# A change to a kernel

A Trainium2 kernel in raw Bass. Each change is traced through the code before it is run; then its result is given, and at the end why.

## The inputs

From the reference program:

~~~python
D_MODEL = 1024
BATCH = 1
SEQ = 256
DEPTH = 2
HEAD_DIM = 64
ROPE_THETA = 500000.0
ROT_DIM = HEAD_DIM // 4
GRID_W = 64
EPS = 1e-6
NEG_INF = -1e30
QBLK = 128
A_HEADS = 3 * D_MODEL // (4 * HEAD_DIM)
A_WIDTH = A_HEADS * HEAD_DIM
A_PATTERNS = ((128, 1), (512, 4), (2048, 16))
B_GROUP_DIM = 64
B_GROUPS = D_MODEL // (4 * B_GROUP_DIM)
B_WIDTH = B_GROUPS * B_GROUP_DIM
B_CHUNK = 128
EVEN_IN = 3 * A_WIDTH + 2 * B_WIDTH
C_HEADS = D_MODEL // (2 * HEAD_DIM)
C_Q_RANK = D_MODEL // 4
C_KV_RANK = D_MODEL // 8
C_NOPE = HEAD_DIM
C_ROPE = HEAD_DIM // 2
C_V = HEAD_DIM
D_HEADS = D_MODEL // (2 * HEAD_DIM)
D_KV_HEADS = 2
D_GROUP = D_HEADS // D_KV_HEADS
D_THETA = 10000.0
ODD_IN = C_Q_RANK + C_KV_RANK + C_ROPE + (D_HEADS + 2 * D_KV_HEADS) * HEAD_DIM
N_EXPERTS = 16
EC_FACTOR = 2
EXPERT_FF = 512
N_Q_HEADS = 8
N_KV_HEADS = 2
GROUP = N_Q_HEADS // N_KV_HEADS
WINDOW = 128
ATTN_BLOCK = WINDOW
Q_WIDTH = N_Q_HEADS * HEAD_DIM
KV_WIDTH = N_KV_HEADS * HEAD_DIM
def setup_inputs(seed=0):
    out = dict(first_inputs(seed))
    for name, value in second_inputs(seed + 1).items():
        if name != "x":
            out[name + "_2"] = value
    return out
def setup_inputs(seed=0):
    import zlib
    import numpy as np
    out = dict(_drawn_inputs(seed))
    spreads = {}
    factors = {'even_gmlp_norm': 2.966,
     'even_b_spatial': 2.881,
     'odd_cq_norm': 8.0,
     'odd_ckv_norm': 8.0,
     'odd_dq_norm': 8.0,
     'odd_dk_norm': 8.0,
     'norm_ffn1_2': 4.677,
     'norm_mix_2': 3.495,
     'norm_ffn2_2': 5.541,
     'attn_sinks_2': 18.126,
     'conv_ln_g_2': 22.343,
     'conv_ln_b_2': 23.126,
     'gate_a_b_2': 51.319,
     'gate_x_b_2': 33.801,
     'norm_final_2': 22.141,
     'conv_b_b_2': 8.0,
     'lru_conv_b_2': 4.944,
     'rel_bias_2': 3.226}
    for name, (base, spread) in spreads.items():
        noise = np.random.default_rng([zlib.crc32(name.encode()), seed]).standard_normal(out[name].shape)
        drawn = base * np.exp(spread * noise) if base else spread * noise
        out[name] = jnp.asarray(drawn.astype(out[name].dtype))
    for name, factor in factors.items():
        out[name] = (out[name] * factor).astype(out[name].dtype)
    return out
~~~

## The kernel

This version passes the check below. Parts that the changes do not touch are left out, as marked.

~~~python
from contextlib import ExitStack
import concourse.bass as bass
import numpy as np
from concourse import mybir
F32 = mybir.dt.float32
F32R = mybir.dt.float32r
ACT = mybir.ActivationFunctionType
ALU = mybir.AluOpType
AX = mybir.AxisListType
P = 128
T = 256
NT = T // P
D = 1024
KD = D // P
SLOT = 4096
RING = 6
EPS, LN_EPS = 1e-6, 1e-5
OFF = -1e30
E, CAP = 16, 32
GRP = P // CAP
FF = 2816
FT = FF // P
UNITS = 3 * FT
UNIT = SLOT // 4
SPLIT = 4
HD = 64
A_HEADS, C_HEADS, G_HEADS, S_HEADS = 12, 8, 8, 8
C_DIM = 96
KW = 31
LW = 4
STAGES = [("a_in", 6), ("a_out", 2), ("moe0", 3 * E), ("c_in", 3), ("c_up", 1), ("c_out", 2), ("moe1", 3 * E),
          ("ffn0", 17), ("s_in", 4), ("s_out", 2), ("ffn1", 17), ("ffn2", 17), ("r_in", 4), ("r_gate", 1),
          ("r_out", 2), ("ffn3", 17)]
START, N_SLOTS = {}, 0
# ... lines 35 to 37 left out
PARAMS = [("gains", 10 * KD), ("router", 2 * KD * E), ("gmlp", 256), ("wsT", 4 * P), ("bs", 4), ("cgain", 3),
          ("dgain", 640), ("sinks", 8), ("relb", 8), ("convw", 4 * KW), ("convb", 4), ("lng", 512), ("lnb", 512),
          ("rconvw", KD * LW), ("rconvb", KD), ("gab", KD), ("gxb", KD), ("lam", KD)]
CONSTS = [("ident", P), ("flip", P), ("band", 2 * T), ("ropeA", 4 * 16), ("ropeC", 4 * 32), ("ropeD", 4 * 64),
          ("iota", CAP), ("half", 32)]
def columns(parts):
    at, out = 0, {}
    for name, n in parts:
        out[name] = (at, at + n)
        at += n
    return out, at
PCOL, NPARAM = columns(PARAMS)
CCOL, NCONST = columns(CONSTS)
SPAN = 512
def build(nc, stream, params, consts, buckets, final_rows, x_in, out):
    ctx = ExitStack()
    with ctx:
        def sb(name, shape, dt=F32):
            return ctx.enter_context(nc.sbuf_tensor(name, shape, dt))
        def sem(name):
            return ctx.enter_context(nc.semaphore(name))
# ... lines 59 to 62 left out
        hT_base = nc.sbuf_base
        hT = sb("hT", [P, KD, T])
        cat_base = nc.sbuf_base
        cat = sb("cat", [P, NT, D])
# ... lines 67 to 72 left out
        bank = [ctx.enter_context(nc.psum_tensor(f"bank{i}", [P, 512], F32)) for i in range(8)]
        spread = nc.dram_tensor("spread", [8, SPAN], F32)
        def pc(name):
            return par[:, PCOL[name][0]:PCOL[name][1]]
        def cc(name):
            return con[:, CCOL[name][0]:CCOL[name][1]]
        ident, flip = cc("ident"), cc("flip")
        gains = pc("gains").rearrange("p (n k) -> p n k", k=KD)
        W = work
        def region(at, shape):
            n = int(np.prod(shape))
            ap = W[:, at:at + n]
            if len(shape) == 2:
                return ap.rearrange("p (a b) -> p a b", a=shape[0])
            if len(shape) == 3:
                return ap.rearrange("p (a b c) -> p a b c", a=shape[0], b=shape[1])
            return ap
        def part(name, base, at, shape):
            return nc.alloc_sbuf_tensor_at(name, [P] + shape, F32R, offset=base + 4 * at)
        hT_hi = part("hT_hi", hT_base, 0, [KD, T])
        norm_lo, cat_lo = part("norm_lo", cat_base, 0, [KD, T]), part("cat_lo", xn_base, 0, [KD, T])
        act_hi, act_lo = part("act_hi", work_base, 3072, [2, T]), part("act_lo", work_base, 3584, [2, T])
        unit_hi, unit_lo = part("unit_hi", work_base, 5632, [SPLIT, UNIT]), part("unit_lo", work_base, 9728, [SPLIT, UNIT])
        few_hi, few_lo = part("few_hi", cat_base, 0, [2, UNIT]), part("few_lo", work_base, 12312, [2, UNIT])
        TMP = 14848 - 3072
# ... lines 98 to 168 left out
        def ge(eng, s, v):
            if v > 0:
                eng.wait_ge(s, v)
        def slot(n):
            return ring[:, n % RING, :]
        def loaded(eng, n):
            eng.wait_ge(slot_in[n % RING], 16 * (n // RING + 1))
        def used(eng, n):
            eng.wait_ge(slot_used[n % RING], n // RING + 1)
        def release(ins, n):
            ins.then_inc(slot_used[n % RING], 1)
        dve_steps = [0]
        def step(eng, ins):
            ins.then_inc(dve_step, 1)
            dve_steps[0] += 1
            eng.wait_ge(dve_step, dve_steps[0])
        def norm_groups(q):
            groups = []
            for b in range(4):
                pieces = [(xn[:, t, (2 * b + kk) * P:(2 * b + kk + 1) * P], kk * T + t * P, P, P)
                          for kk in range(2) for t in range(NT)]
                outs = [(hT[:, 2 * b + kk, :], (P, kk * T, T), gains[:, q, 2 * b + kk:2 * b + kk + 1])
                        for kk in range(2)]
                groups.append((pieces, outs))
            return groups
        def cat_groups():
            groups = []
            for b in range(4):
                pieces = [(cat[:, t, (2 * b + kk) * P:(2 * b + kk + 1) * P], kk * T + t * P, P, P)
                          for kk in range(2) for t in range(NT)]
                groups.append((pieces, [(hT[:, 2 * b:2 * b + 2, :].rearrange("p a b -> p (a b)"), (P, 0, 512), None)]))
            return groups
        def pair_groups(blocks):
            groups = []
            for i in range(0, len(blocks), 2):
                pieces, outs = [], []
                for kk, (src, rows, dst) in enumerate(blocks[i:i + 2]):
                    pieces += [(src(t), kk * T + t * P, rows, P) for t in range(NT)]
                    outs.append((dst, (rows, kk * T, T), None))
                groups.append((pieces, outs))
            return groups
        uA = region(0, (NT, FF))
        qkA = region(5632, (12, T))
        A_GROUPS = pair_groups([(lambda t, b=b: uA[:, t, b * P:(b + 1) * P], P, qkA[:, b, :]) for b in range(12)])
# ... lines 213 to 276 left out
        TURNS, TURN_AT = [], {}
# ... lines 278 to 284 left out
        SPLIT_TURNS = ("n0", "cat_a", "n2", "cat_c", "n4", "cat_s", "n6", "n7", "n9")
# ... lines 286 to 291 left out
        def turn_pe(pe, name, lo=0, hi=None):
            first, end = TURN_AT[name]
            for g in range(first + lo, end if hi is None else first + hi):
                if g >= 4:
                    pe.wait_ge(*TURN_DONE[g - 4])
                for src, at, rows, cols in TURNS[g][0]:
                    last = nc.tensor.transpose(bank[g % 4][0:rows, at:at + cols], src, ident)
                last.then_inc(turned, 1)
# ... lines 300 to 313 left out
        def split_evac(eng, which, name, j):
# ... lines 315 to 320 left out
            for kk in range(2):
                k = 2 * j + kk
                src, high = bank[g % 4][:, kk * T:(kk + 1) * T], hT_hi[:, k, :]
                gain = None if name.startswith("cat") else gains[:, int(name[1:]), k:k + 1]
                if which == 0:
# ... lines 326 to 332 left out
        def turns_out(eng, name):
            first, end = TURN_AT[name]
            for g in range(max(first, end - 2), end):
                eng.wait_ge(*TURN_DONE[g])
        def gate_unit(f):
            return max(3 * f - 1, 0)
        def up_unit(f):
            return max(3 * f, 1)
        def down_unit(f):
            return min(3 * f + 4, UNITS - 1)
        PASS = 8
        PASS_UNITS = 3 * PASS
        STAGE_UNITS = {"a_in": 24, "a_out": 8, "c_in": 12, "c_out": 8, "ffn0": UNITS, "s_out": 8, "ffn1": UNITS,
                       "ffn2": UNITS, "r_out": 8, "ffn3": UNITS}
        def slot_end(name, u):
            return u % 4 == 3 or u == STAGE_UNITS[name] - 1
        def low_count(name, u):
            return sum(1 for i in range(u + 1) if not slot_end(name, i))
        UNIT_BASE, LOW_BASE = {}, {}
# ... lines 352 to 354 left out
        def raw_unit(name, u):
            return slot(START[name] + u // 4)[:, (u % 4) * UNIT:(u % 4 + 1) * UNIT]
        def depth(name):
            return 2 if name == "r_out" else SPLIT
        def high_buf(name, u):
            return (few_hi if name == "r_out" else unit_hi)[:, u % depth(name), :]
        def low_buf(name, u):
            return (few_lo if name == "r_out" else unit_lo)[:, u % depth(name), :]
        def split_high(act, name, u, it=0):
            n = START[name] + u // 4
            if u % 4 == 0:
                act.wait_ge(slot_in[n % RING], 16 * (n // RING + 1) + 16 * it)
            if u >= depth(name):
                act.wait_ge(unit_used, UNIT_BASE[name] + u - depth(name) + 1 + PASS_UNITS * it)
            nc.scalar.activation(high_buf(name, u), raw_unit(name, u), ACT.Copy).then_inc(hi_done, 1)
        def split_low(v, name, u, it=0):
            n = START[name] + u // 4
            v.wait_ge(hi_done, UNIT_BASE[name] + u + 1 + PASS_UNITS * it)
            low = nc.vector.tensor_tensor(low_buf(name, u), raw_unit(name, u), high_buf(name, u).bitcast(F32),
                                          ALU.subtract)
            low.then_inc(slot_used[n % RING] if slot_end(name, u) else lo_done, 1)
        def high_ready(pe, name, u, it=0):
            pe.wait_ge(hi_done, UNIT_BASE[name] + u + 1 + PASS_UNITS * it)
        def low_ready(pe, name, u, it=0):
            n = START[name] + u // 4
            if slot_end(name, u):
                pe.wait_ge(slot_used[n % RING], n // RING + 1 + it)
            else:
                pe.wait_ge(lo_done, LOW_BASE[name] + low_count(name, u) + (PASS_UNITS - RING) * it)
        PROJ, PROJ_AT = [], {}
        SPLIT_PROJ = {"a_in": "n0", "a_out": "cat_a", "c_in": "n2", "c_out": "cat_c", "s_out": "cat_s", "r_out": None}
        def plain(n, width, last=True):
            w = slot(n).rearrange("p (k n) -> p k n", k=KD)
            return (n, KD, lambda k: w[:, k, 0:width], lambda k, t: hT[:, k, t * P:(t + 1) * P], width, last)
        def up(n, tiles, first, base, stride, width, last):
            return (n, tiles, lambda k: slot(n)[:, base + k * stride:base + k * stride + width],
                    lambda k, t: cT[:, first + k, t * P:(t + 1) * P], width, last)
        def stage(name, items):
            PROJ_AT[name] = (len(PROJ), len(PROJ) + len(items))
            PROJ.extend(items)
# ... lines 395 to 400 left out
        stage("c_up", [up(n, 2, 0, 0, 768, 512, False), up(n, 2, 0, 512, 768, 256, False),
                       up(n, 1, 2, 1536, 0, 512, False), up(n, 1, 2, 2048, 0, 512, True)])
        stage("c_out", [plain(START["c_out"] + c, 512) for c in range(2)])
        n = START["s_in"]
# ... lines 405 to 407 left out
        LAST_ADDS = {PROJ_AT[s][1] - 1 for s in ("a_out", "c_out", "s_out", "r_out")}
        def split_stage(m):
            for name in SPLIT_PROJ:
                first, end = PROJ_AT[name]
                if first <= m < end:
                    return name, m - first
            return None
        def late_up(m):
            return PROJ_AT["c_up"][0] + 2 <= m < PROJ_AT["c_up"][1]
        def proj_bank(m, t):
            return bank[(4 if split_stage(m) or late_up(m) else 0) + 2 * t + m % 2]
        def freed(m, t):
            return sum(1 for i in range(m + 1) if not (i in LAST_ADDS and (t == 1 or split_stage(i)[0] in TAILS)))
# ... lines 421 to 434 left out
        def split_proj_pe(pe, name):
# ... lines 436 to 438 left out
            for m in range(first, end):
# ... lines 440 to 443 left out
                if m in LAST_ADDS and name in TAILS:
                    for t in range(NT):
                        for j in range(4):
# ... lines 447 to 451 left out
                            for kk in range(2):
                                for left, right in ((hT_hi, high), (left_lo, high), (hT_hi, low)):
                                    mm = nc.tensor.matmul(proj_bank(m, t)[:, 0:width],
                                                          left[:, 2 * j + kk, t * P:(t + 1) * P], right[:, kk, 0:width],
                                                          start=(j == 0 and kk == 0 and right is high and left is hT_hi),
                                                          stop=(j == 3 and kk == 1 and right is low),
                                                          skip_group_check=True)
                            if t == 1:
                                mm.then_inc(unit_used, 1)
# ... lines 461 to 463 left out
                for j in range(4):
# ... lines 465 to 470 left out
                    for kk in range(2):
                        for t in range(NT):
                            for left in (hT_hi, left_lo):
                                nc.tensor.matmul(proj_bank(m, t)[:, 0:width], left[:, 2 * j + kk, t * P:(t + 1) * P],
                                                 high[:, kk, 0:width], start=(j == 0 and kk == 0 and left is hT_hi),
                                                 stop=False, skip_group_check=True)
                    low_ready(pe, name, u)
                    for kk in range(2):
                        for t in range(NT):
                            mm = nc.tensor.matmul(proj_bank(m, t)[:, 0:width], hT_hi[:, 2 * j + kk, t * P:(t + 1) * P],
                                                  low[:, kk, 0:width], start=False, stop=(j == 3 and kk == 1),
                                                  skip_group_check=True)
                    mm.then_inc(unit_used, 1)
        def split_proj(eng, which, name, dst=None, midway=None):
# ... lines 485 to 498 left out
        def proj_out(eng, m, t):
            if split_stage(m):
                name, c = split_stage(m)
                eng.wait_ge(unit_used, UNIT_BASE[name] + 4 * c + 4)
            elif t == 1 and PROJ[m][5]:
                used(eng, PROJ[m][0])
            else:
                eng.wait_ge(proj_done[t], sum(1 for i in range(m + 1)
                                              if not (t == 1 and PROJ[i][5]) and split_stage(i) is None))
        def proj_copy_one(eng, m, t, dst):
            proj_out(eng, m, t)
            src = proj_bank(m, t)[:, 0:PROJ[m][4]]
            if t == 0:
                nc.scalar.activation(dst, src, ACT.Copy).then_inc(proj_free[t], 1)
            else:
                nc.vector.tensor_copy(dst, src).then_inc(proj_free[t], 1)
        def proj_copy(eng, name, t, dst):
            first, end = PROJ_AT[name]
            for m in range(first, end):
                proj_copy_one(eng, m, t, dst(m - first))
        def projected(eng, name):
            m = PROJ_AT[name][1] - 1
            eng.wait_ge(proj_free[0], freed(m, 0))
            eng.wait_ge(proj_free[1], freed(m, 1))
        def residual_add(v, name):
            first, end = PROJ_AT[name]
            for m in range(first, end):
                for t in range(NT):
                    early = m == end - 1 and t == 0 and name in TAILS
                    if early:
                        v.wait_ge(tail_done, TAILS.index(name) + 1)
                    else:
                        proj_out(v, m, t)
                    xs = x[:, t, (m - first) * 512:(m - first + 1) * 512]
                    add = nc.vector.tensor_tensor(xs, proj_bank(m, t)[:, :], xs, ALU.add)
                    if early:
                        add.then_inc(x_half, 1)
                    else:
                        add.then_inc(x_ready if m == end - 1 and t == 1 else proj_free[t], 1)
        X_SOURCE = [(x_loaded, 16), (x_ready, 1), (scatter_added, 4), (x_ready, 2), (scatter_added, 8), (x_ready, 3),
                    (x_ready, 4), (x_ready, 5), (x_ready, 6), (x_ready, 7), (x_ready, 8), (x_ready, 9)]
        TAILS = ["a_out", "c_out", "ffn0", "s_out", "ffn1", "ffn2", "ffn3"]
        X_HALF = {1: 1, 3: 2, 6: 3, 7: 4, 8: 5, 9: 6, 11: 7}
        POWERS = {name: i for i, name in enumerate(
            ["n0", "gmlp", "n1", "n2", "latents", "heads", "n3", "f0", "n4", "n5", "ln", "n6", "n7", "n8", "n9", "f1"])}
        SS, MS, RS = 64, 66, 68
        STAGE_AFTER = {"n2": "c_in", "n4": "ffn0", "n6": "ffn1", "n7": "ffn2", "n9": "ffn3"}
        EARLY = 2
        def norm_act(act, p, name=None):
            act.wait_ge(*((x_half, X_HALF[p]) if p in X_HALF else X_SOURCE[p]))
            squares = W[:, D:2 * D]
            nc.scalar.activation(squares, x[:, 0, :], ACT.Square, accum_out=stat[:, SS:SS + 1]).then_inc(sq_done, 1)
            if name in STAGE_AFTER:
                act.wait_ge(*X_SOURCE[p])
                for u in range(EARLY):
                    split_high(act, STAGE_AFTER[name], u)
            if name is not None:
                act.wait_ge(power_out, POWERS[name] + 1)
                nc.scalar.activation(xn[:, 0, :], x[:, 0, :], ACT.Copy, scale=stat[:, RS:RS + 1]).then_inc(xn_done[0], 1)
        def power_pool(pool, name, src, dst, w):
            pool.wait_ge(power_in, POWERS[name] + 1)
            nc.gpsimd.tensor_tensor(stat[:, dst:dst + w], stat[:, src:src + w], cc("half")[:, 0:w],
                                    ALU.pow).then_inc(power_out, 1)
        def norm_root(v, p, name):
            v.wait_ge(*X_SOURCE[p])
            nc.vector.tensor_tensor_reduce(xn[:, 1, :], x[:, 1, :], x[:, 1, :], 1.0, 0.0, ALU.mult, ALU.add,
                                           stat[:, SS + 1:SS + 2]).then_inc(sq_done, 1)
            v.wait_ge(sq_done, 2 * (p + 1))
            nc.vector.tensor_scalar(stat[:, MS:MS + 2], stat[:, SS:SS + 2], 1.0 / D, EPS, ALU.mult,
                                    ALU.add).then_inc(power_in, 1)
            v.wait_ge(power_out, POWERS[name] + 1)
        def norm_dve(v, p, q):
            norm_root(v, p, f"n{q}")
            nc.vector.tensor_scalar(xn[:, 1, :], x[:, 1, :], stat[:, RS + 1:RS + 2], None, ALU.mult).then_inc(xn_done[1], 1)
            if f"n{q}" in STAGE_AFTER:
                for u in range(EARLY):
                    split_low(v, STAGE_AFTER[f"n{q}"], u)
            if f"n{q}" not in SPLIT_TURNS:
                turn_evac(v, 1, f"n{q}")
        def norm_pe(pe, q):
            pe.wait_ge(xn_done[0], q + 1)
            pe.wait_ge(xn_done[1], q + 1)
            turn_pe(pe, f"n{q}")
            if f"n{q}" not in SPLIT_TURNS:
                turns_out(pe, f"n{q}")
        def final_norm(v, p, i):
            norm_root(v, p, f"f{i}")
            v.wait_ge(final_in, 16 * (i + 1))
            for t in range(NT):
                last = nc.vector.scalar_tensor_tensor(x[:, t, :], x[:, t, :], stat[:, RS + t:RS + t + 1],
                                                      W[:, 0:D] if i else cat[:, 0, :], ALU.mult, ALU.mult)
                if i == 1 and t == 0:
                    last.then_inc(x_half, 1)
            last.then_inc(x_ready, 1)
        def half_rows(h):
            return slice(64 * (h % 2), 64 * (h % 2) + 64)
        band = cc("band")
        HEADS = {
            "a": [(qkA[half_rows(h), h // 2, :], qkA[half_rows(h), 6 + h // 2, :],
                   lambda s, h=h: uA[:, s, 1536 + h * HD:1536 + (h + 1) * HD], HD ** -0.5, band, None, h * HD)
                  for h in range(A_HEADS)],
            "c": [(qcT[0:C_DIM, h, :], kcT[0:C_DIM, h, :], lambda s, h=h: upkv[:, s, h * P + HD:(h + 1) * P],
                   C_DIM ** -0.5, None, None, h * HD) for h in range(C_HEADS)]
                 + [(dT[half_rows(h), h // 2, :], dT[half_rows(h), 4 + h // 4, :],
                     lambda s, h=h: uC[:, s, 1152 + (h // 4) * HD:1152 + (h // 4 + 1) * HD],
                     HD ** -0.5, None, None, 512 + h * HD) for h in range(G_HEADS)],
            "s": [(qkS[half_rows(h), h // 2, :], qkS[half_rows(h), 4 + h // 4, :],
                   lambda s, h=h: uS[:, s, 640 + (h // 4) * HD:640 + (h // 4 + 1) * HD],
                   HD ** -0.5, bias_s[:, h, :], h, h * HD) for h in range(S_HEADS)],
        }
        HEAD_AT = {"a": 0, "c": A_HEADS, "s": A_HEADS + C_HEADS + G_HEADS}
        SINK_NEG = 128
        def attend_pe(pe, name):
            g0, heads = HEAD_AT[name], HEADS[name]
            for i in range(len(heads) + 3):
                if i < len(heads):
                    g, (q, k, *_) = g0 + i, heads[i]
                    ge(pe, masked_done, g - 1)
                    for t in range(NT):
                        mm = nc.tensor.matmul(bank[4 + g % 2][:, t * T:(t + 1) * T], q[:, t * P:(t + 1) * P], k,
                                              start=True, stop=True)
                    mm.then_inc(scores_done, 1)
                if 2 <= i < len(heads) + 2:
                    g = g0 + i - 2
                    pe.wait_ge(probs_done, g + 1)
                    ge(pe, probsT_done, g - 1)
                    for s in range(NT):
                        for t in range(NT):
                            mm = nc.tensor.matmul(bank[6 + g % 2][:, s * T + t * P:s * T + (t + 1) * P],
                                                  probs[:, g % 3, t * T + s * P:t * T + (s + 1) * P], ident,
                                                  start=True, stop=True)
                    mm.then_inc(probs_turned, 1)
                if i >= 3:
                    g, v = g0 + i - 3, heads[i - 3][2]
                    pe.wait_ge(probsT_done, g + 1)
                    ge(pe, cat_done, g - 1)
                    for t in range(NT):
                        for s in range(NT):
                            mm = nc.tensor.matmul(bank[2 + g % 2][:, t * HD:(t + 1) * HD],
                                                  probsT[:, g % 2, s * T + t * P:s * T + (t + 1) * P], v(s),
                                                  start=(s == 0), stop=(s == NT - 1))
                    mm.then_inc(heads_done, 1)
        def attend_act(act, name):
            g0, heads = HEAD_AT[name], HEADS[name]
            for i in range(len(heads) + 2):
                if i < len(heads):
                    g, at = g0 + i, 16 * ((g0 + i) % 4)
                    act.wait_ge(masked_done, g + 1)
                    for t in range(NT):
                        row = probs[:, g % 3, t * T:(t + 1) * T]
                        last = nc.scalar.activation(row, row, ACT.Exp, bias=stat[:, at + t:at + t + 1],
                                                    accum_out=stat[:, at + 2 + t:at + 3 + t])
                    if heads[i][5] is not None:
                        last = nc.scalar.activation(stat[:, at + 6:at + 8], stat[:, at + 4:at + 6], ACT.Exp)
                    last.then_inc(probs_done, 1)
                if i >= 2:
                    g = g0 + i - 2
                    act.wait_ge(probs_turned, g + 1)
                    ge(act, heads_done, g - 1)
                    nc.scalar.activation(probsT[:, g % 2, :], bank[6 + g % 2][:, :], ACT.Copy).then_inc(probsT_done, 1)
        def attend_dve(v, name, between=None):
            g0, heads = HEAD_AT[name], HEADS[name]
            for i in range(len(heads) + 3):
                if i < len(heads):
                    scale, bias, sink = heads[i][3:6]
                    g, at = g0 + i, 16 * ((g0 + i) % 4)
                    v.wait_ge(scores_done, g + 1)
                    ge(v, probs_turned, g - 2)
                    if bias is None:
                        step(v, nc.vector.tensor_scalar(probs[:, g % 3, :], bank[4 + g % 2][:, :], scale, None,
                                                        ALU.mult))
                    else:
                        step(v, nc.vector.scalar_tensor_tensor(probs[:, g % 3, :], bank[4 + g % 2][:, :], scale,
                                                               bias, ALU.mult, ALU.add))
                    top = nc.vector.tensor_reduce(stat[:, at:at + 2],
                                                  probs[:, g % 3, :].rearrange("p (t s) -> p t s", t=NT), AX.X,
                                                  ALU.max, negate=True)
                    if sink is not None:
                        step(v, top)
                        step(v, nc.vector.tensor_scalar(stat[:, at:at + 2], stat[:, at:at + 2],
                                                        stat[:, SINK_NEG + sink:SINK_NEG + sink + 1], None, ALU.min))
                        top = nc.vector.tensor_scalar(stat[:, at + 4:at + 6], stat[:, at:at + 2],
                                                      pc("sinks")[:, sink:sink + 1], None, ALU.add)
                    top.then_inc(masked_done, 1)
                if i >= 3:
                    g, at = g0 + i - 3, 16 * ((g0 + i - 3) % 4)
                    v.wait_ge(probs_done, g + 1)
                    sums = stat[:, at + 2:at + 4]
                    if heads[i - 3][5] is not None:
                        step(v, nc.vector.tensor_tensor(sums, sums, stat[:, at + 6:at + 8], ALU.add))
                    step(v, nc.vector.reciprocal(stat[:, at + 8:at + 10], sums))
                    v.wait_ge(heads_done, g + 1)
                    col = heads[i - 3][6]
                    nc.vector.tensor_tensor(cat[:, :, col:col + HD],
                                            bank[2 + g % 2][:, 0:NT * HD].rearrange("p (t c) -> p t c", t=NT),
                                            stat[:, at + 8:at + 10].unsqueeze(2).to_broadcast([P, NT, HD]),
                                            ALU.mult).then_inc(cat_done, 1)
                if between is not None:
                    between(i)
        def rope(v, items, half, signal=None, at=TMP):
            temps = []
            for view, cos, sin in items:
                h, r = view.shape[1], view.shape[2]
                a, b = region(at, (h, r)), region(at + h * r, (h, r))
                at += 2 * h * r
                temps.append((a, b))
                nc.vector.tensor_tensor(a, view, cos.unsqueeze(1).to_broadcast([P, h, r]), ALU.mult)
                for lo in range(0, r, 2 * half):
                    mid, hi = lo + half, lo + 2 * half
                    nc.vector.tensor_tensor(b[:, :, lo:mid], view[:, :, mid:hi],
                                            sin[:, lo:mid].unsqueeze(1).to_broadcast([P, h, half]), ALU.mult)
                    last = nc.vector.tensor_tensor(b[:, :, mid:hi], view[:, :, lo:mid],
                                                   sin[:, mid:hi].unsqueeze(1).to_broadcast([P, h, half]), ALU.mult)
            step(v, last)
            for (view, _, _), (a, b) in zip(items, temps):
                last = nc.vector.tensor_tensor(view, a, b, ALU.add)
            if signal is None:
                step(v, last)
            else:
                last.then_inc(signal, 1)
# ... lines 719 to 755 left out
        def a_mix_act(act):
            split_proj(act, 0, "a_in", lambda c: uA[:, 0, c * 512:c * 512 + PROJ[PROJ_AT["a_in"][0] + c][4]])
            projected(act, "a_in")
            act.wait_ge(params_in, 16)
            nc.scalar.activation(uA[:, :, 2304:2816], uA[:, :, 2304:2816], ACT.Gelu_apprx_tanh).then_inc(gelu_done, 1)
            turn_evac(act, 0, "a")
            attend_act(act, "a")
            split_proj(act, 0, "a_out")
        def a_mix_pe(pe):
# ... lines 765 to 771 left out
            for t in range(NT):
                for g in range(4):
                    mm = nc.tensor.matmul(bank[0][:, t * 256 + g * HD:t * 256 + (g + 1) * HD], wsT[:, g, :],
                                          gate_v[:, t, g * HD:(g + 1) * HD], start=True, stop=True)
            mm.then_inc(gating_done, 1)
            attend_pe(pe, "a")
# ... lines 778 to 840 left out
        def c_mix_act(act):
            split_proj(act, 0, "c_in", lambda c: uC[:, 0, c * 512:c * 512 + PROJ[PROJ_AT["c_in"][0] + c][4]])
            turn_evac(act, 0, "c1")
            proj_copy(act, "c_up", 0, lambda c: (upq[:, 0, 0:512], upq[:, 0, 512:768], upkv[:, 0, 0:512],
                                                 upkv[:, 0, 512:1024])[c])
            turn_evac(act, 0, "c3")
            turn_evac(act, 0, "c2")
            attend_act(act, "c")
            split_proj(act, 0, "c_out")
# ... lines 850 to 867 left out
        def moe_pe(pe, l, n0):
            q = 1 if l == 0 else 3
            s, a, d = 15 * l, 7 * l, 11 * l
            for t in range(NT):
                for k in range(KD):
                    mm = nc.tensor.matmul(bank[4][:, t * E:(t + 1) * E], hT[:, k, t * P:(t + 1) * P],
                                          router[:, l, k, :], start=(k == 0), stop=(k == KD - 1))
            mm.then_inc(route_pe, 1)
# ... lines 876 to 909 left out
            def group(g, first):
                seen = 4 * l + g
                for e in range(GRP):
                    na, nb, nd = n0 + 3 * e, n0 + 3 * e + 1, n0 + 3 * e + 2
                    for half, n in enumerate((na, nb)):
                        pe.wait_ge(slot_in[n % RING], 16 * (n // RING + 1) + 32 * g)
                        w = slot(n).rearrange("p (k m c) -> p k m c", k=4, m=2)
                        for kk in range(4):
                            for j in range(4):
                                mm = nc.tensor.matmul(bank[4 + e % 2][32 * j:32 * j + 32, 0:256],
                                                      hcur[:, 4 * half + kk, e * CAP:(e + 1) * CAP],
                                                      w[:, kk, :, j * P:(j + 1) * P],
                                                      start=(half == 0 and kk == 0), stop=(half == 1 and kk == 3),
                                                      skip_group_check=True)
                        if half == 0:
                            release(mm, na)
# ... lines 926 to 935 left out
                    for j in range(4):
                        for i in range(4):
                            mm = nc.tensor.matmul(bank[7][32 * i:32 * i + 32, 0:256],
                                                  actT_e[:, e % 2, j * CAP:(j + 1) * CAP],
                                                  w[:, j, i * 256:(i + 1) * 256], start=(j == 0), stop=(j == 3),
                                                  skip_group_check=True)
                            if j == 0 and i == 0:
                                release(mm, nb)
# ... lines 944 to 951 left out
                for t in range(NT):
                    for half in range(2):
                        mm = nc.tensor.matmul(bank[2 * t + half][:, :], pcur[:, t * P:(t + 1) * P],
                                              ybuf[:, half * 512:(half + 1) * 512], start=True, stop=True)
                mm.then_inc(scattered, 1)
            group(0, True)
            with pe.Fori(1, E // GRP) as g:
                pe.wait_ge(staged, 3 * l + g)
                group(g, False)
        def moe_act(act, l, n0):
# ... lines 962 to 973 left out
            def others():
                for k in range(0, KD, 2):
                    act.wait_ge(route_pe, s + 6 + k)
                    nc.scalar.activation(hsel[:, 1:GRP, k, :], bank[k % 4][:, P:].rearrange("p (g c) -> p g c", g=GRP - 1),
                                         ACT.Copy, scale=gains[:, q, k:k + 1]).then_inc(route_act, 1)
                act.wait_ge(route_pe, s + 14)
                nc.scalar.activation(pcur, bank[0][:, 0:T], ACT.Copy)
                nc.scalar.activation(putT[:, 1, :], bank[0][:, T:2 * T], ACT.Copy).then_inc(route_act, 1)
            def group(g, first):
                seen = 4 * l + g
                for e in range(GRP):
# ... lines 985 to 994 left out
                    if first and e == 1:
                        others()
            group(0, True)
            with act.Fori(1, E // GRP) as g:
                group(g, False)
        def moe_dve(v, l, n0):
# ... lines 1001 to 1003 left out
            nc.vector.tensor_reduce(stat[:, 72:74], bank[4][:, 0:NT * E].rearrange("p (t e) -> p t e", t=NT), AX.X,
                                    ALU.max, negate=True).then_inc(route_dve, 1)
            v.wait_ge(route_act, a + 1)
            step(v, nc.vector.reciprocal(stat[:, 76:78], stat[:, 74:76]))
# ... lines 1008 to 1038 left out
            def others():
                for k in range(1, KD, 2):
                    v.wait_ge(route_pe, s + 6 + k)
                    nc.vector.tensor_scalar(hsel[:, 1:GRP, k, :],
                                            bank[k % 4][:, P:].rearrange("p (g c) -> p g c", g=GRP - 1),
                                            gains[:, q, k:k + 1], None, ALU.mult).then_inc(route_dve, 1)
                v.wait_ge(route_pe, s + 15)
                nc.vector.tensor_copy(putT[:, 2:4, :].rearrange("p a b -> p (a b)"),
                                      bank[1][:, :]).then_inc(route_dve, 1)
            def group(g, first):
# ... lines 1049 to 1070 left out
                last.then_inc(scatter_added, 1)
            group(0, True)
            with v.Fori(1, E // GRP) as g:
                group(g, False)
        def moe_pool(pool, l):
            pool.wait_ge(route_act, 7 * l + 7)
            pool.wait_ge(route_dve, 11 * l + 11)
            with pool.Fori(1, E // GRP) as g:
                pool.wait_ge(scattered, 4 * l + g + 1)
                nc.gpsimd.tensor_copy(hcur.rearrange("p k c -> p (k c)"), W[:, bass.ds(g * (KD * P), KD * P)])
                nc.gpsimd.tensor_copy(pcur, W[:, bass.ds(g * T + 6144, T)]).then_inc(staged, 1)
        FFN_TURNS = {"ffn0": "n4", "ffn1": "n6", "ffn2": "n7", "ffn3": "n9"}
        def ffn_pe(pe, i):
            base, name = FT * i, f"ffn{i}"
            turns = TURN_AT[FFN_TURNS[name]][0]
            def hidden(f, u, at, it):
# ... lines 1087 to 1090 left out
                for k in range(KD):
                    if u == 0 and k % 2 == 0:
                        pe.wait_ge(*TURN_DONE[turns + k // 2])
                    nc.tensor.matmul(out, high[:, k, :], hT_hi[:, k, :], start=(k == 0), stop=False)
                    nc.tensor.matmul(out, high[:, k, :], norm_lo[:, k, :], start=False, stop=False)
                low_ready(pe, name, u, it)
                for k in range(KD):
                    mm = nc.tensor.matmul(out, low[:, k, :], hT_hi[:, k, :], start=False, stop=(k == KD - 1))
                mm.then_inc(unit_used, 1)
            def gate_up(f, it=0):
                if f >= 4:
                    pe.wait_ge(ffn_act, base + f - 3 + PASS * it)
                hidden(f, gate_unit(f), 0, it)
                hidden(f, up_unit(f), T, it)
            def down(f, it=0):
# ... lines 1106 to 1108 left out
                if f == FT - 1:
                    low_ready(pe, name, u, it)
                    for j in range(4):
                        t, half = j // 2, j % 2
                        for left, right in ((act_hi, unit_hi), (act_lo, unit_hi), (act_hi, unit_lo)):
                            mm = nc.tensor.matmul(bank[j][:, :], left[:, f % 2, t * P:(t + 1) * P],
                                                  right[:, u % SPLIT, half * 512:(half + 1) * 512], start=False,
                                                  stop=(right is unit_lo), skip_group_check=True)
                        if j == 1:
                            mm.then_inc(tail_done, 1)
                    mm.then_inc(unit_used, 1)
                    return
                for j in range(4):
                    t, half = j // 2, j % 2
                    for left in (act_hi, act_lo):
                        nc.tensor.matmul(bank[j][:, :], left[:, f % 2, t * P:(t + 1) * P],
                                         unit_hi[:, u % SPLIT, half * 512:(half + 1) * 512],
                                         start=(f == 0 and left is act_hi), stop=False, skip_group_check=True)
                low_ready(pe, name, u, it)
                for j in range(4):
                    t, half = j // 2, j % 2
                    mm = nc.tensor.matmul(bank[j][:, :], act_hi[:, f % 2, t * P:(t + 1) * P],
                                          unit_lo[:, u % SPLIT, half * 512:(half + 1) * 512], start=False,
                                          stop=False, skip_group_check=True)
                mm.then_inc(unit_used, 1)
            gate_up(0)
# ... lines 1135 to 1146 left out
            def tile(f, it=0):
                if f + 1 < FT:
                    split_high(act, name, gate_unit(f + 1), it)
                    split_high(act, name, up_unit(f + 1), it)
                split_high(act, name, down_unit(f), it)
                act.wait_ge(unit_used, UNIT_BASE[name] + up_unit(f) + 1 + PASS_UNITS * it)
                if f >= 2:
                    act.wait_ge(ffn_act, base + f - 1 + PASS * it)
                nc.scalar.activation(silu_f[:, f % 2, :], bank[4 + f % 4][:, 0:T], ACT.Silu).then_inc(ffn_silu, 1)
# ... lines 1156 to 1199 left out
        TAPS = [(j, 2 * pair + c) for pair in range(2) for j in range(KW) for c in range(2)]
        def s_mix_pe(pe):
            n0 = START["s_in"]
            pe.wait_ge(bucket_in, 32)
            nc.tensor.matmul(bank[0][0:8, :], pc("relb")[0:32, :], onehot, start=True, stop=True).then_inc(spread_done, 1)
            places = [(n0, 0, P), (n0, 2 * P, 3 * P), (n0 + 1, 0, P), (n0 + 1, 2 * P, 3 * P)]
            for c, (n, av, ag) in enumerate(places):
# ... lines 1207 to 1209 left out
                for at, col in ((0, av), (T, ag)):
                    for k in range(KD):
                        mm = nc.tensor.matmul(bank[4 + c][:, at:at + T], w[:, k, col:col + P], hT[:, k, :],
                                              start=(k == 0), stop=(k == KD - 1))
                if c % 2 == 0:
# ... lines 1215 to 1222 left out
            for h in range(S_HEADS):
                ge(pe, bias_out, h - 3)
                nc.tensor.matmul(bank[4 + h % 4][:, :], flip, rows_s[:, h, :], start=True,
                                 stop=True).then_inc(bias_done, 1)
            pe.wait_ge(turn_src, 6)
            turn_pe(pe, "s1")
# ... lines 1229 to 1262 left out
            def conv_silu():
                act.wait_ge(ln_done, 1)
                nc.scalar.activation(cat[:, :, 512:1024], cat[:, :, 512:1024], ACT.Silu).then_inc(conv_cat, 1)
# ... lines 1266 to 1273 left out
            def gated(c):
                v.wait_ge(wide_act, c + 1)
                nc.vector.tensor_tensor(glu[:, c, KW - 1:], gate_s[:, c % 2, :], bank[4 + c][:, 0:T],
                                        ALU.mult).then_inc(wide_dve, 1)
# ... lines 1278 to 1328 left out
        def r_mix_pe(pe):
            n0 = START["r_in"]
            def halves(g):
# ... lines 1332 to 1337 left out
                for i in range(2):
                    col = (g % 2) * 256 + i * P
                    for k in range(KD):
                        mm = nc.tensor.matmul(bank[g % 4][:, i * T:(i + 1) * T], w[:, k, col:col + P], hT[:, k, :],
                                              start=(k == 0), stop=(k == KD - 1))
                if g % 2:
# ... lines 1344 to 1350 left out
            for h in range(KD):
# ... lines 1352 to 1354 left out
                for m in range(2):
                    mm = nc.tensor.matmul(bank[4 + h % 4][:, m * T:(m + 1) * T],
                                          slot(n)[:, (m * KD + h) * P:(m * KD + h + 1) * P], rec[:, h, :],
                                          start=True, stop=True)
                if h == KD - 1:
                    release(mm, n)
# ... lines 1361 to 1365 left out
        def r_mix_act(act):
            n0 = START["r_in"]
            act.wait_ge(rec_dve, 1)
            nc.scalar.activation(stat[:, 176:184], stat[:, 168:176], ACT.Exp).then_inc(rec_act, 1)
            act.wait_ge(rec_dve, 2)
            nc.scalar.activation(stat[:, 192:200], stat[:, 184:192], ACT.Ln).then_inc(rec_act, 1)
            for g in range(2):
                r_gelu_act(act, g)
        def r_gelu_act(act, g):
            if g % 2:
                used(act, START["r_in"] + 2 + g // 2)
            else:
                act.wait_ge(wide_done, 5 + g // 2)
            nc.scalar.activation(gate_r[:, 2 * g:2 * g + 2, :].rearrange("p a b -> p (a b)"), bank[g][:, :],
                                 ACT.Gelu_apprx_tanh).then_inc(wide_act, 1)
        def r_gates_act(act):
# ... lines 1382 to 1399 left out
            for j in range(4):
                if j < 2:
                    split_high(act, "r_out", j)
                act.wait_ge(rec_out, j + 1)
                nc.scalar.activation(hT_hi[:, 2 * j:2 * j + 2, :], tnh[:, 2 * j:2 * j + 2, :], ACT.Copy).then_inc(rec_hi, 1)
            for u in range(2, 8):
                split_high(act, "r_out", u)
        def r_mix_dve(v):
# ... lines 1408 to 1459 left out
            def output(j):
                two = slice(2 * j, 2 * j + 2)
                step(v, nc.vector.tensor_tensor(tnh[:, two, :], tnh[:, two, :], inp[:, two, :], ALU.mult))
                for k in range(2 * j, 2 * j + 2):
                    last = nc.vector.tensor_tensor_scan(rec[:, k, :], dec[:, k, :], tnh[:, k, :], 0.0, ALU.mult, ALU.add)
                step(v, last)
                v.wait_ge(wide_act, 5 + j)
                nc.vector.tensor_tensor(tnh[:, two, :], rec[:, two, :], gate_r[:, two, :], ALU.mult).then_inc(rec_out, 1)
            def output_low(j):
                two = slice(2 * j, 2 * j + 2)
                v.wait_ge(rec_hi, j + 1)
                nc.vector.tensor_tensor(cat_lo[:, two, :], tnh[:, two, :], hT_hi[:, two, :].bitcast(F32),
                                        ALU.subtract).then_inc(rec_lo, 1)
            output(0)
# ... lines 1474 to 1511 left out
            def norm(p, q):
                norm_act(act, p, f"n{q}")
                if f"n{q}" not in SPLIT_TURNS:
                    turn_evac(act, 0, f"n{q}")
# ... lines 1516 to 1574 left out
        def _(pool):
            pool.wait_ge(const_in, 32)
            for name in POWERS:
                src, dst, w = {"gmlp": (80, 104, 8), "latents": (80, 104, 4), "heads": (84, 108, 20), "ln": (80, 104, 4)}.get(name, (MS, RS, 2))
                power_pool(pool, name, src, dst, w)
                if name == "n1":
                    moe_pool(pool, 0)
                if name == "n3":
                    moe_pool(pool, 1)
# ... lines 1584 to 1606 left out
def rope_table(pos, width, theta):
    half = width // 2
    inv = np.power(np.float32(theta), -np.arange(half, dtype=np.float32) * np.float32(2.0 / width)).astype(np.float32)
    ang = pos.astype(np.float32)[:, None] * inv[None, :]
    cos, sin = np.cos(ang).astype(np.float32), np.sin(ang).astype(np.float32)
    return np.concatenate([cos, cos], 1), np.concatenate([-sin, sin], 1)
def constant_columns():
    pos = np.arange(T)
    def tiles(a):
        return a.reshape(NT, P, -1).transpose(1, 0, 2).reshape(P, -1)
    def table(pairs):
        cos, sin = (np.concatenate([pair[i] for pair in pairs], 1) for i in range(2))
        return np.concatenate([tiles(cos), tiles(sin)], 1)
# ... lines 1620 to 1623 left out
    parts = {
# ... lines 1625 to 1627 left out
        "iota": np.tile(np.arange(CAP), (P, 1)), "half": np.full((P, 32), -0.5),
    }
    return np.concatenate([parts[name].reshape(P, n) for name, n in CONSTS], 1).astype(np.float32)
def bucket_rows():
    dist = 255 - np.arange(SPAN)
    n = np.maximum(dist, 0)
    nf = np.maximum(n, 16).astype(np.float32)
    large = 16 + (np.log(nf / np.float32(16)) / np.float32(np.log(8.0)) * np.float32(16)).astype(np.int32)
    bucket = np.where(n < 16, n, np.minimum(large, 31))
    onehot = (bucket[None, :] == np.arange(32)[:, None]).astype(np.float32)
    window = np.where((dist >= 0) & (dist < 128), 0.0, OFF).astype(np.float32)
    return np.concatenate([onehot, np.tile(window, (8, 1))], 0)
def by_tile(v):
    return v.reshape(-1, P).T
def rows(v):
    return np.broadcast_to(v.reshape(1, -1), (P, v.size))
# ... lines 1644 to 1664 left out
    def put(n, pieces):
        w, at = s[n].reshape(P, KD, 512), 0
        for m in pieces:
            w[:, :, at:at + m.shape[1]] = m.reshape(KD, P, -1).transpose(1, 0, 2)
            at += m.shape[1]
    def wide(name, m):
        for c in range(0, m.shape[1], 512):
            put(START[name] + c // 512, [m[:, c:c + 512]])
    def experts(name, l):
        for e in range(E):
            n = START[name] + 3 * e
            for m, w in enumerate((i["moe_w_gate"][l, e], i["moe_w_up"][l, e])):
                for half in range(2):
                    s[n + half].reshape(P, 4, 2, 512)[:, :, m] = w[512 * half:512 * half + 512].reshape(4, P, 512)\
                        .transpose(1, 0, 2)
            s[n + 2].reshape(P, 4, D)[:] = i["moe_w_down"][l, e].reshape(4, P, D).transpose(1, 0, 2)
    def ffn(name, g, u, d):
        cut = lambda m, f: m[:, f * P:(f + 1) * P].reshape(KD, P, P).transpose(1, 0, 2).reshape(P, UNIT)
        units = []
        for f in range(FT):
            units += [cut(g, f), cut(u, f)] + ([d[(f - 1) * P:f * P]] if f else [])
        units.append(d[(FT - 1) * P:])
        for n, m in enumerate(units):
            s[START[name] + n // 4][:, (n % 4) * UNIT:(n % 4 + 1) * UNIT] = m
# ... lines 1689 to 1717 left out
def kernel(**inputs):
# ... lines 1719 to 1727 left out
    args = {name: nc.dram_tensor(name, a.shape, mybir.dt.from_np(a.dtype), kind="ExternalInput").ap()
            for name, a in arrays.items()}
    out = nc.dram_tensor("out", (T, D), F32, kind="ExternalOutput").ap()
# ... lines 1731 to 1734 left out
~~~

## The check

Each version is built for the chip and then run in the instruction-level simulator with its race detector on. The run must end, and the outputs must be finite and agree with the reference within bounds. A version can fail by a data race, a semaphore race, a deadlock, NaN or inf, wrong values, a read of memory that it has not written, or a refusal by the build. The simulator fills memory that was never written with NaN and refuses most reads of bytes that still belong to an earlier tile.

## Change 1, to the kernel above

~~~diff
--- before.py
+++ after.py
@@ -608,8 +608,15 @@
         }
         HEAD_AT = {"a": 0, "c": A_HEADS, "s": A_HEADS + C_HEADS + G_HEADS}
         SINK_NEG = 128
+        def fill_pe(name):
+            left, n = (hT, 5) if name == "s" else (hT_hi, 20)
+            for i in range(n):
+                nc.tensor.matmul(bank[1][:, :], left[:, 0, 0:P], left[:, 0:2, :].rearrange("p a b -> p (a b)"),
+                                 start=True, stop=True)
         def attend_pe(pe, name):
             g0, heads = HEAD_AT[name], HEADS[name]
+            if name != "c":
+                fill_pe(name)
             for i in range(len(heads) + 3):
                 if i < len(heads):
                     g, (q, k, *_) = g0 + i, heads[i]
~~~

### Trace

1. Hunk, part one: `fill_pe` is new. It issues 20 matmuls from `hT_hi` (float32r) for "a", or 5 from `hT` (fp32) for "s", into all of `bank[1]`, with no wait and no increment. Part two: `attend_pe` calls it first, except for "c". No semaphore target, buffer or slot index changes.

2. Are the operands legal? `left[:, 0, 0:P]` is [128,128] stationary; `left[:, 0:2, :]` rearranges to a contiguous [128,512] moving operand. The output is 512 fp32, which is 2048 bytes, one bank. Both operands of each call share one dtype, and `hT_hi` already feeds float32r matmuls in `split_proj_pe`. `hT` already feeds fp32 matmuls in `s_mix_pe`. Closed.

3. Are the bytes of `hT_hi` written before the fill in "a"? The a_in projection reads `hT_hi[:, 2 * j + kk, ...]`, which for j=0 is k=0 and 1, exactly the fill's slices. It stands earlier on the same PE stream, so whatever wait guarded it also precedes the fill.

4. Who may overwrite `hT_hi` while the fill reads it? The next printed producer is the cat_a evacuation. It needs the transposes of `turn_pe`, which end in `last.then_inc(turned, 1)` and come after attention on PE. The Trainium skill's TensorE page states that matmuls start and complete in program order, so all 20 fills have finished by that increment. Lines inside `split_evac` are left out; its bank source cannot exist before those transposes.

5. Is bank 1 still being read at the start of "a"? The n0 turn has groups 0 to 3 and `A_GROUPS` has six more, 4 to 9, if they follow directly; banks are 0,1,2,3,0,1. Group 9 writes bank 1 after waiting `TURN_DONE[5]`. The first score matmul reads `qkA` and its own wait is `ge(pe, masked_done, g - 1)`, a no-op at g=0, so evacuation of the "a" turn must be waited for before `attend_pe`. `turns_out` is built for this: it waits groups 8 and 9. The call sits in the left-out lines 765 to 771, but heads 10 and 11 read `qkA` blocks 5 and 11, with block 11 coming from the last group, which is bank 1.

6. Does another user share bank 1 in "a"? a_in and a_out have `split_stage`, so `proj_bank` gives banks 4 to 7. Gating writes only `bank[0]`: t*256 + g*64 ends at 512. Attention uses 4/5, 6/7 and 2/3. So the vector engine reading the gating result touches bank 0, and no different engine meets the fill there.

7. In "s", does a projection copy still read bank 1? Its plain projections use `2 * t + m % 2`, so an odd m at t=0 lands in bank 1. That result must be copied into `uS` before transposing; PE has `pe.wait_ge(turn_src, 6)` before `turn_pe(pe, "s1")`. The relative-bias matmul uses bank 0, and the flip matmuls use `bank[4 + h % 4]`. The s1 evacuations feed `qkS`, which attention reads with no first-trip wait of its own for them, so they too need completion before it. The exact waits after line 1228 are left out.

8. Is fp32 `hT` valid for "s"? n5 is absent from `SPLIT_TURNS`, so `turn_evac` fills `hT` and `norm_pe` runs `turns_out`. The s-input matmuls read `hT[:, k, :]` for every k, including 0 and 1. The next printed writer is the cat_s evacuation, ordered behind `turned` as in step 4. A scratch use of `hT` inside left-out s-mix lines is not visible; no printed line has one.

9. Does leftover data in bank 1 matter? Nothing reads the fill. Each later result there begins with a transpose or a start=True matmul on PE, among them `turn_pe` for cat_a or cat_s and later the MoE scatter or FFN down. Those writes follow in PE order, and the fill's start=True clears only bits of bank 1, where no accumulation group is open: heads accumulate in banks 2 and 3.

10. Could counts or progress change? The fill increments nothing and waits for nothing, so `scores_done` and the rest keep their values: head 0 still gives 1. It only delays PE. No space is allocated.

11. The forecast is a pass. The riskiest access is the unguarded write of `bank[1]` straight after the transposes; it is closed by the need for complete `qkA`/`qkS` before the first score matmul, through `eng.wait_ge(*TURN_DONE[g])` in `turns_out`. The remaining doubt is a hidden writer of `hT` or reader of bank 1 in the left-out s-mix lines.

Verdict before the run: it passes the check (chance of passing: 85 in 100).

### Result

The version passed the check. It also gave the right result on a Trainium2 chip.

## Why change 1 passed

A near version read memory that it had not written, or went out of bounds:

~~~text
RuntimeError: Attempt to read data for sbuf tensor hT_hi_49 (id: 16) accessed memory that's potentially conflicting with
  - hT (line 56, 
~~~

From that version to this one:

~~~diff
--- before.py
+++ after.py
@@ -609,12 +609,13 @@
         HEAD_AT = {"a": 0, "c": A_HEADS, "s": A_HEADS + C_HEADS + G_HEADS}
         SINK_NEG = 128
-        def fill_pe(n):
+        def fill_pe(name):
+            left, n = (hT, 5) if name == "s" else (hT_hi, 20)
             for i in range(n):
-                nc.tensor.matmul(bank[1][:, :], hT_hi[:, 0, 0:P], hT_hi[:, 0:2, :].rearrange("p a b -> p (a b)"),
+                nc.tensor.matmul(bank[1][:, :], left[:, 0, 0:P], left[:, 0:2, :].rearrange("p a b -> p (a b)"),
                                  start=True, stop=True)
         def attend_pe(pe, name):
             g0, heads = HEAD_AT[name], HEADS[name]
             if name != "c":
-                fill_pe(20)
+                fill_pe(name)
             for i in range(len(heads) + 3):
                 if i < len(heads):
~~~

`hT` (F32) and `hT_hi` (F32R) share storage: `part("hT_hi", hT_base, 0, [KD, T])` places the second name on the first one's base. The operand name must therefore match the last writer.

For "a", `SPLIT_TURNS` holds "n0", and the a_in matmuls already read `hT_hi` slices 0 and 1 earlier on PE. For "s", the turn is n5, which is not in `SPLIT_TURNS`. `turn_evac` runs and the s-input matmuls read `hT`. The line that keeps this right is `left, n = (hT, 5) if name == "s" else (hT_hi, 20)`.

The near version read `hT_hi` for both names. Its message refuses a read of `hT_hi_49` because the memory conflicts with `hT`. The message names the pair but not the instruction; the "s" fill is likely, since the "a" operand is unchanged. The rule comes from the message and the check's text.

The aliasing refusal is about names. The near version on a chip is not run; this version was right on a chip.

The unguarded write of `bank[1]` was the other risk. No matmul of attention uses that bank, and the TensorE page has matmuls complete in program order. The waits before the call are left out, so the run, not a printed line, closes the cross-engine part.

The trace in hindsight. The forecast was right. Step 8 decided it: n5 is outside `SPLIT_TURNS`, so `hT` is the written name. It never states that `hT_hi` lies on the same bytes, although step 8 treats the cat_s evacuation as the writer of `hT`.

Step 11 is false in "the need for complete `qkA`/`qkS` before the first score matmul". Head 0 of "a" reads blocks 0 and 6 only; block 11 is first read by heads 10 and 11. In "s", head 0 reads blocks 0 and 4. Step 5's "must be waited for before `attend_pe`" overreaches for the same reason, and so does step 7's "so they too need completion before it".

Steps 4, 5, 7 and 8 lean on left-out lines. The result settles, for the simulated run, the doubts about a hidden reader of bank 1 and a hidden writer of `hT`.

To carry over. When added filler matmuls read an existing buffer that has two names on the same bytes, check at each call site which name was written last, and check separately who may still be reading the PSUM bank they overwrite.
